# A change to a kernel

A Trainium2 kernel in raw Bass. Each change is traced through the code before it is run; then its result is given, and at the end why.

## The inputs

From the reference program:

~~~python
D_MODEL = 2048
BATCH = 1
SEQ = 256
DEPTH = 2
HEAD_DIM = 128
GRID_W = 64
BLOCK = 128
EPS = 1e-6
A_HEADS = 8
NA_ROWS = 8
NA_COLS = 16
B_Q_HEADS = 8
B_KV_HEADS = 2
AXIAL_THETA = 10000.0
C_Q_HEADS = 12
C_KV_HEADS = 4
C_WINDOW = 128
C_SIDE_BLOCKS = -(-C_WINDOW // BLOCK)
D_DILATIONS = ((128, 1), (512, 4), (2048, 16))
D_GROUPS = len(D_DILATIONS)
D_SLOTS = 4
D_Q_HEADS = D_GROUPS * D_SLOTS
ROPE_THETA = 500000.0
ROPE_DIMS = HEAD_DIM // 4
FFN_HIDDEN = ((-(-8 * D_MODEL // 3)) + 255) // 256 * 256
N_EVEN = (DEPTH + 1) // 2
N_ODD = DEPTH // 2
AB_IN = (3 * A_HEADS + B_Q_HEADS + 2 * B_KV_HEADS) * HEAD_DIM
AB_OUT = (A_HEADS + B_Q_HEADS) * HEAD_DIM
CD_IN = (C_Q_HEADS + 2 * C_KV_HEADS + D_Q_HEADS + 2 * D_SLOTS) * HEAD_DIM
CD_OUT = (C_Q_HEADS + D_SLOTS) * HEAD_DIM
kernel_name = "hybrid_natten_axial_window_dilated_encoder"
_drawn_inputs = setup_inputs
def setup_inputs(seed: int = 0) -> dict:
    key = jax.random.key(seed)
    ks = jax.random.split(key, 20)
    nrm = lambda k, shape, sc: jax.random.normal(k, shape, jnp.float32) * sc
    gain = lambda k, shape: 1.0 + 0.05 * jax.random.normal(k, shape, jnp.float32)
    return {
        "x": nrm(ks[0], (BATCH, SEQ, D_MODEL), 1.0),
        "attn_norm": gain(ks[1], (DEPTH, D_MODEL)),
        "ffn_norm": gain(ks[2], (DEPTH, D_MODEL)),
        "ab_w_in": nrm(ks[3], (N_EVEN, D_MODEL, AB_IN), D_MODEL ** -0.5),
        "ab_w_out": nrm(ks[4], (N_EVEN, AB_OUT, D_MODEL), AB_OUT ** -0.5),
        "a_q_norm": gain(ks[5], (N_EVEN, HEAD_DIM)),
        "a_k_norm": gain(ks[6], (N_EVEN, HEAD_DIM)),
        "a_rpb": nrm(ks[7], (N_EVEN, A_HEADS, 2 * NA_ROWS - 1, 2 * NA_COLS - 1), 0.5),
        "b_q_norm": gain(ks[8], (N_EVEN, HEAD_DIM)),
        "b_k_norm": gain(ks[9], (N_EVEN, HEAD_DIM)),
        "cd_w_in": nrm(ks[10], (N_ODD, D_MODEL, CD_IN), D_MODEL ** -0.5),
        "cd_w_out": nrm(ks[11], (N_ODD, CD_OUT, D_MODEL), CD_OUT ** -0.5),
        "c_q_norm": gain(ks[12], (N_ODD, HEAD_DIM)),
        "c_k_norm": gain(ks[13], (N_ODD, HEAD_DIM)),
        "c_sink": nrm(ks[14], (N_ODD, C_Q_HEADS), 0.5),
        "d_q_norm": gain(ks[15], (N_ODD, HEAD_DIM)),
        "d_k_norm": gain(ks[16], (N_ODD, HEAD_DIM)),
        "w_gate": nrm(ks[17], (DEPTH, D_MODEL, FFN_HIDDEN), D_MODEL ** -0.5),
        "w_up": nrm(ks[18], (DEPTH, D_MODEL, FFN_HIDDEN), D_MODEL ** -0.5),
        "w_down": nrm(ks[19], (DEPTH, FFN_HIDDEN, D_MODEL), FFN_HIDDEN ** -0.5),
    }
def setup_inputs(seed=0):
    import zlib
    import numpy as np
    out = dict(_drawn_inputs(seed))
    spreads = {}
    factors = {'attn_norm': 2.739,
     'a_q_norm': 5.45,
     'a_k_norm': 6.192,
     'b_q_norm': 8.0,
     'b_k_norm': 8.0,
     'c_q_norm': 8.0,
     'c_k_norm': 8.0,
     'c_sink': 8.0,
     'd_q_norm': 8.0,
     'd_k_norm': 8.0}
    for name, (base, spread) in spreads.items():
        noise = np.random.default_rng([zlib.crc32(name.encode()), seed]).standard_normal(out[name].shape)
        drawn = base * np.exp(spread * noise) if base else spread * noise
        out[name] = __import__('jax').numpy.asarray(drawn.astype(out[name].dtype))
    for name, factor in factors.items():
        out[name] = (out[name] * factor).astype(out[name].dtype)
    return out
~~~

## The kernel

This version passes the check below. Parts that the changes do not touch are left out, as marked.

~~~python
from contextlib import ExitStack
import concourse.bass as bass
from concourse import mybir
F32 = mybir.dt.float32
F32R = mybir.dt.float32r
BF16 = mybir.dt.bfloat16
ALU = mybir.AluOpType
ACT = mybir.ActivationFunctionType
AX = mybir.AxisListType
P = 128
SEQ = 256
TOK = SEQ // P
D_MODEL = 2048
FFN = 5632
DH = 128
N = 512
KC = D_MODEL // P
HC = FFN // P
XT = D_MODEL // N
HT = FFN // N
EPS = 1e-6
SCALE = DH ** -0.5
RING = 4
LEAD = RING - 1
UC = 2
KU = KC // UC
DOWN_UNITS = [(k, 2) for k in range(0, 20, 2)] + [(k, 1) for k in range(20, 24)] + [(k, 2) for k in range(24, HC, 2)]
DU = len(DOWN_UNITS)
assert DU % RING == 0 and KU % RING == 0 and sum(n for _, n in DOWN_UNITS) == HC
AB_TILES = [(8, "kv_b", 0), (6, "q_b", 0), (7, "q_b", 4), (0, "q_a", 0), (2, "k_a", 0), (4, "v_a", 0),
            (1, "q_a", 4), (3, "k_a", 4), (5, "v_a", 4)]
CD_TILES = [(8, "k_d", 0), (5, "q_d", 0), (6, "q_d", 4), (7, "q_d", 8), (3, "k_c", 0), (4, "v_c", 0),
            (0, "q_c", 0), (1, "q_c", 4), (2, "q_c", 8), (9, "v_d", 0)]
AB_ITEMS = ([("b", h, 25 + 3 * h, 30 + 3 * h, 32 + 3 * h) for h in range(8)]
            + [("a", h, t, t + 4, t + 6) for h, t in enumerate((50, 53, 56, 59, 72, 73, 74, 75))])
CD_ITEMS = ([("d", s, 43 + 4 * s, 48 + 4 * s, pv) for s, pv in enumerate((82, 83, 84, 87))]
# ... lines 37 to 39 left out
AB_CHUNKS = list(range(8, 16)) + list(range(8))
CD_CHUNKS = list(range(8)) + list(range(12, 16)) + list(range(8, 12))
CHUNK_OF = {"a": 0, "b": 8, "c": 0, "d": 12}
MASK_OF = {"c": 0, "d": 1}
OUT_UNITS = [(n, k) for half in range(2) for n in range(2) for k in range(4 * half, 4 * half + 4)]
OUT_UNITS += [(n, k) for n in range(2, XT) for k in range(KU)]
OUT_END = [max(i for i, (tile, _) in enumerate(OUT_UNITS) if tile == n) for n in range(XT)]
PAIR_UNITS = 2 * KU
# ... lines 48 to 85 left out
    def exp_tick(self, n):
        kind, _, at, *_ = self.items[n]
        return at + (3 if kind == "d" else 2)
    def qk_tick(self, p, after):
        return KU * (p + 1) + after
    def raw_stage(self, p):
        return 3 * (self.qk_rank[p] % 2)
    def block_tick(self, p):
        kind = self.tiles[p][1]
        return self.qk_tick(p, {"q_a": 1, "q_c": 1, "k_c": 3, "k_d": 3}.get(kind, 2))
    def tile_of(self, kind, head):
        for p, (_, k, h0) in enumerate(self.tiles):
            if k == kind and h0 <= head < h0 + 4:
                return p
        raise KeyError((kind, head))
# ... lines 101 to 105 left out
    for layer, (tiles, items, chunks) in enumerate(((AB_TILES, AB_ITEMS, AB_CHUNKS), (CD_TILES, CD_ITEMS, CD_CHUNKS))):
# ... lines 107 to 122 left out
    def __init__(self, eng, sem):
        self.eng, self.sem, self.n = eng, sem, 0
    def then(self, ins):
        self.n += 1
        ins.then_inc(self.sem, 1)
        self.eng.wait_ge(self.sem, self.n)
def encoder(nc, x, attn_gain, ffn_gain, ab_w_in, ab_w_out, a_gain, a_bias, b_gain, cd_w_in, cd_w_out,
            cd_gain, cd_gain_rot, sink, w_gate, w_up, w_down, ident, ident16, masks, axial, partial, out):
    ph, mixers, n_units = plan()
    with ExitStack() as ctx:
        def sb(name, shape, dt=F32, c=ctx):
            return c.enter_context(nc.sbuf_tensor(name, shape, dt))
        def sem(name):
            return ctx.enter_context(nc.semaphore(name))
        psum = ctx.enter_context(nc.psum_tensor("psum", [P, 8, N], F32))
        ACC = [psum[:, 0:2, :], psum[:, 2:4, :]]
        SCORES = 2
        TBANK = 5
        OBANK = 7
        ident_sb = sb("ident_sb", [P, P])
# ... lines 143 to 164 left out
        x_res = sb("x_res", [P, TOK, D_MODEL])
# ... lines 166 to 170 left out
        stage = [sb(f"stage{k}", [P, TOK, N]) for k in range(4)]
# ... lines 172 to 199 left out
            cd_pt = sb("cd_pt", [P, 2, TOK, SEQ], c=cd)
            partial_sb = sb("partial_sb", [P, 4, 2, TOK, 32], c=cd)
            cd_gain_sb = sb("cd_gain_sb", [P, 4, DH], c=cd)
        ht_hi = sb("ht_hi", [P, HC, SEQ], F32R)
        ht_lo = sb("ht_lo", [P, HC, SEQ], F32R)
        cd_rot_sb = sb("cd_rot_sb", [P, 4, 2, 32])
        x_loaded = [sem(f"x_loaded{j}") for j in range(XT)]
        ident_loaded = sem("ident_loaded")
        const_loaded = sem("const_loaded")
        const2_loaded = sem("const2_loaded")
        cd_const_loaded = sem("cd_const_loaded")
        bias_loaded = [sem(f"bias_loaded{k}") for k in range(2)]
        w_loaded = [sem(f"w_loaded{s}") for s in range(RING)]
        hi_ready = sem("hi_ready")
        lo_ready = sem("lo_ready")
# ... lines 215 to 246 left out
        def t_bank(f):
            return psum[:, TBANK + f % 2, :].rearrange("p (c t) -> p c t", c=2)
        def wait_read(eng, *fills):
            for f in fills:
                eng.wait_ge(t_read[f % 2], f // 2 + 1)
        def o_bank():
            return psum[:, OBANK, 0:SEQ]
        def heads_of(s, n):
            return s[:, :, 0:n * DH].rearrange("p t (h d) -> p t h d", d=DH)
        def keys_tensor(kind):
            return {"kv_b": kt_b, "k_a": kt_a, "k_c": kt_c, "k_d": kt_d}[kind]
        def query_tile(kind, h0):
            return {"q_b": qt_b, "q_a": qt_a, "q_c": qt_c, "q_d": qt_d}[kind][:, h0 // 4]
        def query(kind, h, tok):
            return {"a": qt_a, "b": qt_b, "c": qt_c, "d": qt_d}[kind][:, h // 4, tok, h % 4, :]
        def keys(kind, h):
            kt = {"a": kt_a, "b": kt_b, "c": kt_c, "d": kt_d}[kind]
            return kt[:, h // 4, :, :, h % 4, :].rearrange("p a t i -> p t a i")
        def query_scale(m, kind, h):
            return q_scale[:, m.scale_rank[m.tile_of("q_" + kind, h)], :, h % 4]
        def landed_chunk(c):
            return land_sb[:, :, :, c, :].rearrange("p a t i -> p t a i")
        def pt_of(layer, n):
            if layer == 0:
                return ab_pt[:, n % 2]
            return d_pt[:, n] if n < 4 else cd_pt[:, n % 2]
        def residual_use(layer, name, n):
            p = ph[name, layer]
            if name == "down":
                return 0, n + p["a"]
            return (1, p["b"]) if n == 1 else (0, p["a"] + max(n - 1, 0))
        def residual_units(layer, name, n):
            p = ph[name, layer]
            return p["u"] + (OUT_END[n] + 1 if name == "out" else (n + 1) * DU)
        def wait_residual(eng, layer, name, n):
            pair, use = residual_use(layer, name, n)
            eng.wait_ge(acc_free[pair], use * 2 + 2)
        def moved(name, n):
            return name == "out" and isinstance(n, int) and n < 2
        def turn_count(layer, name, n):
            return n + (ph[name, layer]["th"] - 2 * XT) // 2 + 1 - 2 * (layer + 1)
        def split_count(layer, name, half):
            return ph[name, layer]["th"] - 2 * XT + half + 1
        RES = {("out", 0): 0, ("down", 0): XT, ("out", 1): 2 * XT, ("down", 1): 3 * XT}
        LN_OF = {("out", 0): 1, ("down", 0): 2, ("out", 1): 3}
        GAIN_OF = [0, 2, 1, 3]
# ... lines 293 to 295 left out
        block_dram = nc.dram_tensor("block_dram", (P, 4, TOK * 4 * 32), F32, kind="Internal").ap()
        block = ctx.enter_context(nc.Block())
        @block.sync
        def _(sp):
            def load(u, slot, src, c0, n, cols, first=False):
                if not first:
                    sp.wait_ge(lo_ready, u - RING + 1)
                rows = src[c0 * P:(c0 + n) * P, cols].rearrange("(c p) n -> p c n", p=P)
                sp.dma_start(w_raw[:, slot, 0:n, :], rows).then_inc(w_loaded[slot], 16)
            def load_input(j):
                xv = x.rearrange("(t p) n -> p t n", p=P)
                sp.dma_start(x_res[:, :, j * N:(j + 1) * N], xv[:, :, j * N:(j + 1) * N]).then_inc(x_loaded[j], 16)
            def move_blocks(layer, v):
                m = mixers[layer]
                moves = [(m.block_tick(p) + RING + LEAD + 1, p) for p in m.qk_tiles]
                moves += [(KU * len(m.tiles) + OUT_END[n] + RING + LEAD + 1, None) for n in range(2)]
                for i, (at, p) in enumerate(moves):
                    move = m.move0 + i
                    kind = "residual" if p is None else m.tiles[p][1]
                    run = TOK * 32 * (2 if kind == "kv_b" else 4)
                    if v == at:
                        sp.wait_ge(blocks_ready, move + 1)
                        if move:
                            sp.wait_ge(landed, 64 * move)
                        sp.dma_start(block_dram[:, :, 0:run], turn_sb[:, :, 0:run]
                                     ).then_inc(blocks_out, 16)
                    if v == at + 1:
                        sp.wait_ge(blocks_out, 16 * (move + 1))
                        if kind[0] == "k":
                            dst = keys_tensor(kind)[:, m.tiles[p][2] // 4]
                        else:
                            dst = land_sb[:]
                            done = m.finish_rank[p] if p is not None else m.finished + len(m.finish_rank)
                            if done:
                                sp.wait_ge(qk_ready, done)
                            if i == len(moves) - 1:
                                sp.wait_ge(tile_split, split_count(layer, "out", 1))
                        dst = dst.rearrange("p a t c i -> p a (t c i)")
                        for b in range(4):
                            src = block_dram[:, b, 0:run].rearrange("(a j) x -> j a x", a=4)
                            sp.dma_start(dst[32 * b:32 * b + 32], src).then_inc(landed, 64 // 4)
            constants = [(axial_sb[:], axial, const2_loaded), (b_gain_sb[:], b_gain, const2_loaded),
                         (gain_a[:], a_gain, const2_loaded), (sink_sb[:], sink, const2_loaded),
                         (mask_sb[:], masks, const2_loaded), (ident16_sb[:], ident16, const2_loaded),
                         (gain_x[:, 2:4, :], ffn_gain, const2_loaded), (cd_rot_sb[:], cd_gain_rot, const2_loaded),
                         (bias_sb[:, 0], a_bias[0], bias_loaded[0]), (bias_sb[:, 1], a_bias[1], bias_loaded[1])]
            sp.dma_start(ident_sb[:], ident).then_inc(ident_loaded, 16)
            load_input(0)
            for layer in range(2):
                m = mixers[layer]
                for p, (col, _, _) in enumerate(m.tiles):
                    for k in range(KU):
                        u = ph["in", layer]["u"] + KU * p + k
                        if 1 <= u < XT:
                            load_input(u)
                        move_blocks(layer, KU * p + k)
                        load(u, k % RING, w_in[layer], UC * k, UC, slice(col * N, col * N + N), first=u < RING)
                        if RING <= u < RING + len(constants) // 2:
                            for dst, src, loaded in constants[2 * (u - RING):2 * (u - RING) + 2]:
                                sp.dma_start(dst, src).then_inc(loaded, 16)
                for i, (n, k) in enumerate(OUT_UNITS):
                    move_blocks(layer, KU * len(m.tiles) + i)
                    load(ph["out", layer]["u"] + i, i % RING, w_out[layer], m.chunks[UC * k], UC,
                         slice(n * N, n * N + N))
                with sp.Fori(0, HT) as i:
                    for half, w in enumerate((w_gate[layer], w_up[layer])):
                        for k in range(KU):
                            load(i * (2 * KU) + (ph["up", layer]["u"] + half * KU + k), k % RING, w, UC * k, UC,
                                 bass.ds(i * N, N))
                with sp.Fori(0, XT) as n:
                    for k, (c0, nc_) in enumerate(DOWN_UNITS):
                        load(n * DU + (ph["down", layer]["u"] + k), k % RING, w_down[layer], c0, nc_, bass.ds(n * N, N))
        @block.tensor
        def _(pe):
            def unit(u, slot, hi, lo, chunks, pair, use, first, last):
                pe.wait_ge(lo_ready, u + 1)
                for tok in range(TOK):
                    if first:
                        pe.wait_ge(acc_free[pair], use * TOK + (tok + 1 - TOK)) if use_positive(use, tok) else None
                    ts = slice(tok * P, tok * P + P)
                    for c, chunk in enumerate(chunks):
                        acc = ACC[pair][:, tok, :]
                        nc.tensor.matmul(acc, hi[:, chunk, ts], w_hi[:, slot, c, :], start=first and c == 0, stop=False)
                        nc.tensor.matmul(acc, hi[:, chunk, ts], w_lo[:, slot, c, :], start=False, stop=False)
                        end = last and c == len(chunks) - 1
                        mm = nc.tensor.matmul(acc, lo[:, chunk, ts], w_hi[:, slot, c, :], start=False, stop=end)
                    if last and tok == 0:
                        mm.then_inc(acc_done[pair], 1)
                mm.then_inc(unit_used, 1)
            def use_positive(use, tok):
                return not isinstance(use, int) or use > 0
            def wait_t_free(f):
                if f >= 2:
                    wait_read(pe, f - 2)
            def transposes(src, bank):
                for c in range(2):
                    for tok in range(TOK):
                        mm = nc.tensor.transpose(t_bank(bank)[:, c, tok * P:tok * P + P], src(c, tok), ident_sb[:])
                mm.then_inc(t_full, 1)
            def attention(layer, t):
                m = mixers[layer]
                for n, (kind, h, _, at, _) in enumerate(m.items):
                    if t == at:
                        f = m.fill["p", n]
                        pe.wait_ge(probs_ready, m.head0 + n + 1)
                        pe.wait_ge(t_read[0], XT + f)
                        slot = 0 if kind == "d" else n % 3
                        transposes(lambda kt, qt: probs[:, slot, qt, kt * P:kt * P + P], 0)
                for n in m.pv:
                    kind, h, _, _, at = m.items[n]
                    if t == at:
                        r = m.pv_rank[n]
                        pe.wait_ge(t_read[0], XT + m.fill["p", n] + 1)
                        vt = {"a": v_a, "b": v_b, "c": v_c, "d": v_d}[kind]
                        vh = {"a": h, "b": h // 4, "c": h // 3, "d": h}[kind]
                        vp = {"a": m.tile_of("v_a", h) if kind == "a" else 0, "b": 0,
                              "c": m.v_tiles[0], "d": m.v_tiles[-1]}[kind]
                        pe.wait_ge(acc_free[0], TOK * (ph["in", layer]["a"] + vp + 1))
                        if m.head0 + r:
                            pe.wait_ge(ot_ready, m.head0 + r)
                        for kt in range(TOK):
                            mm = nc.tensor.matmul(o_bank(), vt[:, kt, vh * DH:vh * DH + DH],
                                                  pt_of(layer, n)[:, kt, :], start=kt == 0, stop=kt == TOK - 1)
                        mm.then_inc(o_full, 1)
                for n, (kind, h, at, *_) in enumerate(m.items):
                    if t == at:
                        need = {"a": ("k_a", h), "b": ("q_b", h), "c": ("q_c", h), "d": ("q_d", 8 + h)}[kind]
                        p = m.tile_of(*need)
                        pe.wait_ge(qk_ready, m.finish_rank[p] + 1)
                        if kind in "cd" and n in (0, 4):
                            pe.wait_ge(const2_loaded, CONST2)
                        for what, count in m.bank_waits[n].items():
                            pe.wait_ge({"biased": biased, "exp_done": exp_done}[what], count)
                        for g, b in enumerate(m.banks[n]):
                            qh = 4 * g + h
                            kh = {"a": h, "b": h // 4, "c": h // 3, "d": h}[kind]
                            for tok in range(TOK):
                                dst = psum[:, SCORES + b, tok * SEQ:tok * SEQ + SEQ]
                                if kind in "cd":
                                    nc.tensor.matmul(dst, ident16_sb[:], mask_sb[:, MASK_OF[kind] + g, tok, :],
                                                     start=True, stop=False)
                                mm = nc.tensor.matmul(dst, query(kind, qh, tok), keys(kind, kh),
                                                      start=kind in "ab", stop=True)
                        mm.then_inc(l_full, 1)
            def input_transposes(j):
                pe.wait_ge(x_loaded[j], 16)
                for half in range(2):
                    wait_t_free(2 * j + half)
                    transposes(lambda c, tok: x_res[:, tok, (4 * j + 2 * half + c) * P:(4 * j + 2 * half + c + 1) * P],
                               half)
            pe.wait_ge(ident_loaded, 16)
            input_transposes(0)
            for layer in range(2):
                m, pi, po, pu, pd = mixers[layer], *(ph[s, layer] for s in ("in", "out", "up", "down"))
                for p in range(len(m.tiles)):
                    for k in range(KU):
                        t = KU * p + k
                        if layer == 0 and p == 0 and k % 2 == 0 and k // 2 + 1 < XT:
                            input_transposes(k // 2 + 1)
                        if p == 0:
                            if layer == 0:
                                wait_read(pe, k)
                            else:
                                pe.wait_ge(tile_split, split_count(0, "down", k))
                        unit(pi["u"] + t, k % RING, xt_hi, xt_lo, (2 * k, 2 * k + 1), 0, pi["a"] + p, k == 0, k == KU - 1)
                        attention(layer, t)
                for i, (n, k) in enumerate(OUT_UNITS):
                    chunks = m.chunks[2 * k:2 * k + 2]
                    if n == 0:
                        ready = max(m.pv_rank[j] for j, (kind, h, *_) in enumerate(m.items) if CHUNK_OF[kind] + h in chunks)
                        pe.wait_ge(ot_ready, m.head0 + ready + 1)
                    pair, use = residual_use(layer, "out", n)
                    unit(po["u"] + i, i % RING, ht_hi, ht_lo, chunks, pair, use, k == 0, k == KU - 1)
                    if i < PAIR_UNITS:
                        attention(layer, KU * len(m.tiles) + i)
                def up_tile(i, first):
                    for half in range(2):
                        for k in range(KU):
                            if first and half == 0:
                                pe.wait_ge(tile_split, split_count(layer, "out", k))
                            unit(i * (2 * KU) + (pu["u"] + half * KU + k), k % RING, xt_hi, xt_lo, (2 * k, 2 * k + 1),
                                 half, i + (pu["a"] if half == 0 else pu["b"]), k == 0, k == KU - 1)
                up_tile(0, True)
                with pe.Fori(0, HT - 1) as j:
                    up_tile(j + 1, False)
                def down_tile(n, first):
                    for k, (c0, nch) in enumerate(DOWN_UNITS):
                        if first:
                            pe.wait_ge(tile_split, split_count(layer, "up", (c0 + nch - 1) // 2))
                        unit(n * DU + (pd["u"] + k), k % RING, ht_hi, ht_lo, range(c0, c0 + nch), 0, n + pd["a"],
                             k == 0, k == DU - 1)
# ... lines 487 to 490 left out
        def _(act):
            def split(u, slot, n=UC, ring_full=True):
                act.wait_ge(w_loaded[slot], loads(u, slot))
                if ring_full:
                    act.wait_ge(unit_used, u - RING + 1)
                nc.scalar.activation(w_hi[:, slot, 0:n, :], w_raw[:, slot, 0:n, :], ACT.Copy).then_inc(hi_ready, 1)
            def loads(u, slot):
                if isinstance(u, int):
                    return 16 * (u // RING + 1)
                return u * (16 // RING) + 16 - (16 // RING) * slot
            def tok_done(pair, tok, uses, units):
                if tok == 0:
                    act.wait_ge(acc_done[pair], uses)
                else:
                    act.wait_ge(unit_used, units)
            def fill_to_xt(f_count, bank, chunk, gain, gain_col):
                act.wait_ge(t_full, f_count)
                for c in range(2):
                    ins = nc.scalar.activation(chunk_of(xt_hi, chunk, c), t_bank(bank)[:, c, :], ACT.Copy,
                                               scale=gain_of(gain, gain_col, c))
                ins.then_inc(t_hi, 1)
            def chunk_of(t, chunk, c):
                return t[:, bass.ds(chunk + c, 1), :].rearrange("p c t -> p (c t)")
            def gain_of(gain, col, c):
                return gain_x[:, gain, bass.ds(col + c, 1)]
            def residual_ssq(layer, name, n):
                wait_residual(act, layer, name, n)
                act.wait_ge(ssq_done, n + XT * LN_OF[name, layer])
                for tok in range(TOK):
                    ins = nc.scalar.activation(stage[2][:, tok, :], stage[0][:, tok, :], ACT.Square,
                                               accum_out=ssq[:, tok, bass.ds(n, 1)])
                ins.then_inc(ssq_done, 1)
            def residual_hi(layer, name, n):
                gain = GAIN_OF[LN_OF[name, layer]]
                if moved(name, n):
                    act.wait_ge(landed, 64 * (mixers[layer].move0 + len(mixers[layer].qk_tiles) + n + 1))
                else:
                    act.wait_ge(turned, turn_count(layer, name, n))
                for half in range(2):
                    for c in range(2 * half, 2 * half + 2):
                        if moved(name, n):
                            dst = xt_hi[:, n * 4 + c, :].rearrange("p (t a i) -> p t a i", t=TOK, a=4)
                            src = landed_chunk(c)
                        else:
                            dst, src = chunk_of(xt_hi, n * 4, c), turn_sb[:, c, :]
                        ins = nc.scalar.activation(dst, src, ACT.Copy, scale=gain_of(gain, n * 4, c))
                    ins.then_inc(t_hi, 1)
            def store(n):
                dst = out.rearrange("(t p) n -> p t n", p=P)
                for tok in range(TOK):
                    act.wait_ge(acc_free[0], n * 2 + (2 * ph["down", 1]["a"] + tok + 1))
                    act.dma_start(dst[:, tok, bass.ds(n * N, N)], stage[0][:, tok, :]).then_inc(stored, 16)
            def silu(layer, i):
                pu = ph["up", layer]
                for tok in range(TOK):
                    tok_done(0, tok, i + (pu["a"] + 1), i * (2 * KU) + (pu["u"] + KU))
                    ins = nc.scalar.activation(stage[0][:, tok, :], ACC[0][:, tok, :], ACT.Silu,
                                               scale=rstd[:, 2 * layer + 1, tok:tok + 1])
                    ins.then_inc(acc_free[0], 1)
            def hidden_hi(layer, i):
                act.wait_ge(turned, turn_count(layer, "up", i))
                for half in range(2):
                    nc.scalar.activation(ht_hi[:, bass.ds(i * 4 + 2 * half, 2), :], turn_sb[:, 2 * half:2 * half + 2, :],
                                         ACT.Copy).then_inc(t_hi, 1)
            def evacuate(layer, p):
                m, pi = mixers[layer], ph["in", layer]
                _, kind, h0 = m.tiles[p]
                if p == 0:
                    act.wait_ge(rstd_ready, 2 * layer + 1)
                    act.wait_ge(x_stored, RES["out", layer] + 1)
                raw = stage[m.raw_stage(p)] if kind[0] in "qk" else None
                if kind[0] in "qk" and m.qk_rank[p] > 1:
                    act.wait_ge(blocks_ready, m.move0 + m.qk_rank[p] - 1)
                for tok in range(TOK):
                    tok_done(0, tok, pi["a"] + p + 1, pi["u"] + KU * (p + 1))
                    scale = rstd[:, 2 * layer, tok:tok + 1]
                    acc = ACC[0][:, tok, :]
                    if kind == "kv_b":
                        nc.scalar.activation(v_b[:, tok, :], acc[:, 2 * DH:], ACT.Copy, scale=scale)
                        nc.scalar.activation(raw[:, tok, 0:2 * DH], acc[:, 0:2 * DH], ACT.Copy,
                                             scale=scale).then_inc(acc_free[0], 1)
                    elif kind[0] == "v":
                        dst = {"v_a": v_a, "v_c": v_c, "v_d": v_d}[kind][:, tok, h0 * DH:h0 * DH + N]
                        nc.scalar.activation(dst, acc, ACT.Copy, scale=scale).then_inc(acc_free[0], 1)
                    else:
                        nc.scalar.activation(raw[:, tok, :], acc, ACT.Copy, scale=scale).then_inc(acc_free[0], 1)
            def attention(layer, t):
# ... lines 578 to 616 left out
                for n, (kind, h, at, *_) in enumerate(m.items):
                    if t == m.exp_tick(n):
# ... lines 619 to 621 left out
                        for tok in range(TOK):
                            bias, den = negmax[:, s, tok:tok + 1], denom[:, s, tok:tok + 1]
                            if kind == "d":
                                src = psum[:, SCORES:SCORES + 3, tok * SEQ:tok * SEQ + SEQ]
                                ins = nc.scalar.activation(probs[:, :, tok, :], src, ACT.Exp, bias=bias, scale=SCALE,
                                                           accum_out=den)
# ... lines 628 to 630 left out
                            else:
                                src = psum[:, SCORES + banks[0], tok * SEQ:tok * SEQ + SEQ]
                                ins = nc.scalar.activation(probs[:, n % 3, tok, :], src, ACT.Exp, bias=bias,
                                                           scale=query_scale(m, kind, h)[:, tok:tok + 1], accum_out=den)
                        if kind == "c":
                            ins = nc.scalar.activation(sinkexp[:, s, :], negmax[:, s, :], ACT.Exp, bias=sink_sb[:, h:h + 1])
                        ins.then_inc(exp_done, 1)
                        if kind == "a" and h + 2 < 8:
                            act.dma_start(bias_sb[:, h % 2], a_bias[h + 2]).then_inc(bias_loaded[h % 2], 16)
            act.dma_start(gain_x[:, 0:2, :], attn_gain).then_inc(const_loaded, 16)
            act.wait_ge(const_loaded, CONST)
            nc.scalar.activation(table_warm[:], gain_x[:, 0, 0:1], ACT.Exp, scale=0.0)
            def input_hi(j):
                for half in range(2):
                    fill_to_xt(2 * j + half + 1, half, 4 * j + 2 * half, 0, 4 * j + 2 * half)
            def input_ssq(j):
                act.wait_ge(x_loaded[j], 16)
                if j:
                    act.wait_ge(ssq_done, j)
                for tok in range(TOK):
                    ins = nc.scalar.activation(stage[2][:, tok, :], x_res[:, tok, j * N:(j + 1) * N], ACT.Square,
                                               accum_out=ssq[:, tok, j:j + 1])
                ins.then_inc(ssq_done, 1)
            for layer in range(2):
                m, pi, po, pu, pd = mixers[layer], *(ph[s, layer] for s in ("in", "out", "up", "down"))
                for p in range(len(m.tiles)):
                    for k in range(KU):
                        u = pi["u"] + KU * p + k
                        if k == LEAD and p:
                            evacuate(layer, p - 1)
                        if layer == 0 and p == 0 and k % 2 == 0:
                            input_hi(k // 2)
                        split(u, k % RING, ring_full=u >= RING)
                        if layer == 0 and p == 0 and k % 2 == 1:
                            input_ssq(k // 2)
                        attention(layer, KU * p + k - LEAD)
                        if layer == 1 and p == 0 and k == LEAD + 3:
                            residual_hi(0, "down", XT - 1)
                        if layer == 1 and p == 0 and k == LEAD + 2:
                            residual_ssq(0, "down", XT - 1)
                            act.wait_ge(unit_used, pi["u"])
# ... lines 672 to 684 left out
                def up_tile(i, first):
                    for half in range(2):
                        for k in range(KU):
# ... lines 688 to 697 left out
                            if not first and half == 0 and k == LEAD + 3:
                                hidden_hi(layer, i - 1)
                up_tile(0, True)
                with act.Fori(0, HT - 1) as j:
                    up_tile(j + 1, False)
                def down_tile(n, first):
                    for k, (_, nch) in enumerate(DOWN_UNITS):
# ... lines 705 to 713 left out
                        elif k == LEAD + 1:
                            store(n - 1)
                down_tile(0, True)
                with act.Fori(0, XT - 1) as j:
                    down_tile(j + 1, False)
            store(XT - 1)
            act.wait_ge(stored, 16 * TOK * (XT + 1))
        @block.vector
        def _(dve):
            step = Steps(dve, dve_step)
            def split(u, slot, n=UC):
                dve.wait_ge(hi_ready, u + 1)
                nc.vector.tensor_tensor(w_lo[:, slot, 0:n, :], w_raw[:, slot, 0:n, :],
                                        w_hi[:, slot, 0:n, :].bitcast(F32), ALU.subtract).then_inc(lo_ready, 1)
            def tok_done(pair, tok, uses, units):
                if tok == 0:
                    dve.wait_ge(acc_done[pair], uses)
                else:
                    dve.wait_ge(unit_used, units)
            def fill_to_xt(hi_count, bank, chunk, gain, gain_col):
                dve.wait_ge(t_hi, hi_count)
                for c in range(2):
                    hi = xt_hi[:, bass.ds(chunk + c, 1), :].rearrange("p c t -> p (c t)")
                    lo = xt_lo[:, bass.ds(chunk + c, 1), :].rearrange("p c t -> p (c t)")
                    ins = nc.vector.scalar_tensor_tensor(out=lo, in0=t_bank(bank)[:, c, :],
                                                         scalar=gain_x[:, gain, bass.ds(gain_col + c, 1)],
                                                         in1=hi.bitcast(F32), op0=ALU.mult, op1=ALU.subtract)
                ins.then_inc(t_read[bank], 1)
            def residual_add(layer, name, n):
                if (name, layer) == ("down", 1):
                    dve.wait_ge(x_stored, RES[name, layer] + 1)
                    dve.wait_ge(stored, n * (16 * TOK) + 16 * TOK)
                else:
                    dve.wait_ge(x_stored, n + (RES[name, layer] + 1))
                    dve.wait_ge(ssq_done, n + XT * LN_OF[name, layer])
                if name == "out" and isinstance(n, int) and 1 <= n <= 2:
                    dve.wait_ge(blocks_ready, mixers[layer].move0 + len(mixers[layer].qk_tiles) + n)
                pair, use = residual_use(layer, name, n)
                for tok in range(TOK):
                    tok_done(pair, tok, use + 1, residual_units(layer, name, n))
                    ins = nc.vector.tensor_tensor(stage[0][:, tok, :], ACC[pair][:, tok, :],
                                                  x_res[:, tok, bass.ds(n * N, N)], ALU.add)
                    ins.then_inc(acc_free[pair], 1)
# ... lines 757 to 771 left out
            def residual_blocks(layer, n):
                m = mixers[layer]
                wait_residual(dve, layer, "out", n)
                blocks(m.move0 + len(m.qk_tiles) + n, stage[0], 4)
# ... lines 776 to 795 left out
            def mean_square(ln):
                dve.wait_ge(ssq_done, XT * (ln + 1))
                nc.vector.tensor_reduce(msq[:], ssq[:], AX.X, ALU.add).then_inc(msq_ready, 1)
            def hidden(layer, i):
                pu = ph["up", layer]
                dve.wait_ge(acc_free[0], i * 2 + (2 * pu["a"] + 2))
                for tok in range(TOK):
                    tok_done(1, tok, i + (pu["b"] + 1), (i + 1) * (2 * KU) + pu["u"])
                    ins = nc.vector.scalar_tensor_tensor(out=stage[1][:, tok, :], in0=ACC[1][:, tok, :],
                                                         scalar=rstd[:, 2 * layer + 1, tok:tok + 1],
                                                         in1=stage[0][:, tok, :], op0=ALU.mult, op1=ALU.mult)
                    ins.then_inc(acc_free[1], 1)
            def hidden_lo(layer, i):
                dve.wait_ge(turned, turn_count(layer, "up", i))
                for half in range(2):
                    dve.wait_ge(t_hi, i * 2 + (ph["up", layer]["th"] + half + 1))
                    cs = bass.ds(i * 4 + 2 * half, 2)
                    ins = nc.vector.tensor_tensor(ht_lo[:, cs, :], turn_sb[:, 2 * half:2 * half + 2, :],
                                                  ht_hi[:, cs, :].bitcast(F32), ALU.subtract)
                    ins.then_inc(tile_split, 1)
# ... lines 816 to 829 left out
            def rotate_partial(which, dst, n1, n0, n2):
                cos = partial_sb[:, which, 0].unsqueeze(2).broadcast_to([P, TOK, 4, 32])
                nc.vector.tensor_tensor(n1, n2, cos, ALU.mult)
                for s in range(2):
                    sin = partial_sb[:, which, 1, :, 16 * s:16 * s + 16].unsqueeze(2).broadcast_to([P, TOK, 4, 16])
                    ins = nc.vector.tensor_tensor(n0[:, :, :, 16 * s:16 * s + 16], n2[:, :, :, 16 - 16 * s:32 - 16 * s],
                                                  sin, ALU.mult)
                step.then(ins)
                step.then(nc.vector.tensor_tensor(dst, n0, n1, ALU.add))
# ... lines 839 to 849 left out
            def head_squares(layer, q, nh):
                dve.wait_ge(sq_ready, mixers[layer].qk0 + q + 1)
                if mixers[layer].qk0 + q:
                    dve.wait_ge(hrstd_ready, TOK * (mixers[layer].qk0 + q))
                for tok in range(TOK):
                    nc.vector.tensor_reduce(head_ssq[:, tok:tok + 1, 0:nh], heads_of(stage[1], nh)[:, tok:tok + 1], AX.X,
                                            ALU.add).then_inc(hssq_ready, 1)
            def scale_heads(layer, q, dst, src):
                nh = dst.shape[2]
                for tok in range(TOK):
                    dve.wait_ge(hrstd_ready, TOK * (mixers[layer].qk0 + q) + tok + 1)
                    r = head_rstd[:, tok, 0:nh].unsqueeze(2).broadcast_to([P, nh, DH])
                    ins = nc.vector.tensor_tensor(dst[:, tok], src[:, tok], r, ALU.mult)
                step.then(ins)
# ... lines 864 to 915 left out
            def attention(layer, t):
# ... lines 917 to 930 left out
                for n, (kind, h, at, *_) in enumerate(m.items):
                    s = n % 4
                    if t == at + 1:
# ... lines 934 to 957 left out
                        else:
                            b = m.banks[n][0]
                            src = psum[:, SCORES + b, :].rearrange("p (t k) -> p t k", t=TOK)
                            step.then(nc.vector.tensor_reduce(rowmax[:, s], src, AX.X, ALU.max))
                        if kind == "d":
# ... lines 963 to 977 left out
                        step.then(nc.vector.reciprocal(rdenom[:, s], denom[:, s]))
                        slot = 0 if kind == "d" else n % 3
                        for tok in range(TOK):
                            ins = nc.vector.tensor_scalar(probs[:, slot, tok, :], probs[:, slot, tok, :],
                                                          rdenom[:, s, tok:tok + 1], None, ALU.mult)
                        ins.then_inc(probs_ready, 1)
            def input_lo(j):
                for half in range(2):
                    fill_to_xt(2 * j + half + 1, half, 4 * j + 2 * half, 0, 4 * j + 2 * half)
            for layer in range(2):
                m, pi, po, pu, pd = mixers[layer], *(ph[s, layer] for s in ("in", "out", "up", "down"))
                for p in range(len(m.tiles)):
                    for k in range(KU):
                        if layer == 1 and p == 0 and k == LEAD - 1:
                            residual_add(0, "down", XT - 1)
                        if layer == 0 and p == 0 and k % 2 == 0:
                            input_lo(k // 2)
                        split(pi["u"] + KU * p + k, k % RING)
                        if layer == 0 and p == 0 and k == KU - 1:
                            mean_square(0)
                        attention(layer, KU * p + k - LEAD)
                        if layer == 1 and p == 0 and LEAD - 1 <= k < LEAD + 3:
                            turn(0, "down", XT - 1, k - LEAD + 1)
                        if layer == 0 and p == 1 and k == 0:
                            dve.wait_ge(const2_loaded, CONST2)
# ... lines 1003 to 1075 left out
        def _(pool):
            step = Steps(pool, pool_step)
            step.then(nc.gpsimd.memset(minus_half[:], -0.5))
            nc.gpsimd.sem_inc(x_stored, 1)
            nc.gpsimd.sem_inc(stored, 16 * TOK)
            def norm_rstd(ln):
                pool.wait_ge(msq_ready, ln + 1)
                step.then(nc.gpsimd.tensor_scalar(msq_eps[:], msq[:], 1.0 / D_MODEL, EPS, ALU.mult, ALU.add))
                nc.gpsimd.tensor_tensor(rstd[:, ln], msq_eps[:], minus_half[:, 0:TOK], ALU.pow).then_inc(rstd_ready, 1)
            def head_rstds(layer):
                m = mixers[layer]
                for q, p in enumerate(m.qk_tiles):
                    nh = 2 if m.tiles[p][1] == "kv_b" else 4
                    for tok in range(TOK):
                        pool.wait_ge(hssq_ready, TOK * (m.qk0 + q) + tok + 1)
                        mean, eps, dst = 1.0 / DH, EPS, head_rstd[:, tok, 0:nh]
                        if p in m.scale_rank:
                            mean, eps, dst = 1.0, DH * EPS, q_scale[:, m.scale_rank[p], tok]
                        step.then(nc.gpsimd.tensor_scalar(head_eps[:, tok, 0:nh], head_ssq[:, tok, 0:nh], mean, eps,
                                                          ALU.mult, ALU.add))
                        nc.gpsimd.tensor_tensor(dst, head_eps[:, tok, 0:nh], minus_half[:, 0:nh],
                                                ALU.pow).then_inc(hrstd_ready, 1)
            def keep_residual(layer, name):
                if name == "out":
                    for n in range(XT):
                        wait_residual(pool, layer, name, n)
                        nc.gpsimd.tensor_copy(x_res[:, :, n * N:n * N + N], stage[0][:]).then_inc(x_stored, 1)
                    return
                with pool.Fori(0, XT) as n:
                    wait_residual(pool, layer, name, n)
                    nc.gpsimd.tensor_copy(x_res[:, :, bass.ds(n * N, N)], stage[0][:]).then_inc(x_stored, 1)
            norm_rstd(0)
            head_rstds(0)
            keep_residual(0, "out")
            norm_rstd(1)
            keep_residual(0, "down")
            norm_rstd(2)
            head_rstds(1)
            keep_residual(1, "out")
            norm_rstd(3)
def rope_tables(pos, dims, theta):
    import numpy as np
    half = dims // 2
    inv = np.exp((-np.log(theta) * np.arange(half) * (2.0 / dims))).astype(np.float32)
    ang = (pos.astype(np.float32)[:, None] * inv[None, :]).astype(np.float32).astype(np.float64)
    cos, sin = np.cos(ang), np.sin(ang)
    return (np.concatenate([cos, cos], 1).astype(np.float32), np.concatenate([-sin, sin], 1).astype(np.float32))
def kernel(**inputs):
# ... lines 1124 to 1128 left out
    cols, rows_n, kr, win = 64, SEQ // 64, min(8, SEQ // 64), 16
    pos = np.arange(SEQ)
    def bcast(v):
        return np.ascontiguousarray(np.broadcast_to(v[None], (P,) + v.shape))
    def by_partition(t):
        return np.ascontiguousarray(np.moveaxis(t.reshape(TOK, P, *t.shape[1:]), 0, 1))
# ... lines 1135 to 1176 left out
    for name, v in arrays.items():
        feeds[f"in_{name}"] = np.ascontiguousarray(v)
        args.append(nc.dram_tensor(f"in_{name}", v.shape, mb.dt.from_np(v.dtype), kind="ExternalInput").ap())
    out = nc.dram_tensor("out", (SEQ, D_MODEL), mb.dt.float32, kind="ExternalOutput").ap()
# ... lines 1181 to 1184 left out
~~~

## The check

Each version is built for the chip and then run in the instruction-level simulator with its race detector on. The run must end, and the outputs must be finite and agree with the reference within bounds. A version can fail by a data race, a semaphore race, a deadlock, NaN or inf, wrong values, a read of memory that it has not written, or a refusal by the build. The simulator fills memory that was never written with NaN and refuses most reads of bytes that still belong to an earlier tile.

## Change 1, to the kernel above

~~~diff
--- before.py
+++ after.py
@@ -26,6 +26,7 @@
 KU = KC // UC
 DOWN_UNITS = [(k, 2) for k in range(0, 20, 2)] + [(k, 1) for k in range(20, 24)] + [(k, 2) for k in range(24, HC, 2)]
 DU = len(DOWN_UNITS)
+WARM = 10
 assert DU % RING == 0 and KU % RING == 0 and sum(n for _, n in DOWN_UNITS) == HC
 AB_TILES = [(8, "kv_b", 0), (6, "q_b", 0), (7, "q_b", 4), (0, "q_a", 0), (2, "k_a", 0), (4, "v_a", 0),
             (1, "q_a", 4), (3, "k_a", 4), (5, "v_a", 4)]
@@ -203,8 +204,9 @@
         ht_hi = sb("ht_hi", [P, HC, SEQ], F32R)
         ht_lo = sb("ht_lo", [P, HC, SEQ], F32R)
         cd_rot_sb = sb("cd_rot_sb", [P, 4, 2, 32])
-        x_loaded = [sem(f"x_loaded{j}") for j in range(XT)]
+        x_loaded = [sem(f"x_loaded{h}") for h in range(KU)]
         ident_loaded = sem("ident_loaded")
+        warm_ready = sem("warm_ready")
         const_loaded = sem("const_loaded")
         const2_loaded = sem("const2_loaded")
         cd_const_loaded = sem("cd_const_loaded")
@@ -302,9 +304,10 @@
                     sp.wait_ge(lo_ready, u - RING + 1)
                 rows = src[c0 * P:(c0 + n) * P, cols].rearrange("(c p) n -> p c n", p=P)
                 sp.dma_start(w_raw[:, slot, 0:n, :], rows).then_inc(w_loaded[slot], 16)
-            def load_input(j):
+            def load_input(h):
+                cols = slice(h * UC * P, (h + 1) * UC * P)
                 xv = x.rearrange("(t p) n -> p t n", p=P)
-                sp.dma_start(x_res[:, :, j * N:(j + 1) * N], xv[:, :, j * N:(j + 1) * N]).then_inc(x_loaded[j], 16)
+                sp.dma_start(x_res[:, :, cols], xv[:, :, cols]).then_inc(x_loaded[h], 16)
             def move_blocks(layer, v):
                 m = mixers[layer]
                 moves = [(m.block_tick(p) + RING + LEAD + 1, p) for p in m.qk_tiles]
@@ -339,14 +342,13 @@
                          (mask_sb[:], masks, const2_loaded), (ident16_sb[:], ident16, const2_loaded),
                          (gain_x[:, 2:4, :], ffn_gain, const2_loaded), (cd_rot_sb[:], cd_gain_rot, const2_loaded),
                          (bias_sb[:, 0], a_bias[0], bias_loaded[0]), (bias_sb[:, 1], a_bias[1], bias_loaded[1])]
-            sp.dma_start(ident_sb[:], ident).then_inc(ident_loaded, 16)
             load_input(0)
             for layer in range(2):
                 m = mixers[layer]
                 for p, (col, _, _) in enumerate(m.tiles):
                     for k in range(KU):
                         u = ph["in", layer]["u"] + KU * p + k
-                        if 1 <= u < XT:
+                        if 1 <= u < KU:
                             load_input(u)
                         move_blocks(layer, KU * p + k)
                         load(u, k % RING, w_in[layer], UC * k, UC, slice(col * N, col * N + N), first=u < RING)
@@ -437,27 +439,30 @@
                                 mm = nc.tensor.matmul(dst, query(kind, qh, tok), keys(kind, kh),
                                                       start=kind in "ab", stop=True)
                         mm.then_inc(l_full, 1)
-            def input_transposes(j):
-                pe.wait_ge(x_loaded[j], 16)
-                for half in range(2):
-                    wait_t_free(2 * j + half)
-                    transposes(lambda c, tok: x_res[:, tok, (4 * j + 2 * half + c) * P:(4 * j + 2 * half + c + 1) * P],
-                               half)
+            def input_transposes(h):
+                pe.wait_ge(x_loaded[h], 16)
+                wait_t_free(h)
+                transposes(lambda c, tok: x_res[:, tok, (2 * h + c) * P:(2 * h + c + 1) * P], h % 2)
+            pe.wait_ge(warm_ready, 1)
+            blank = stage[3][:, 0, :].bitcast(BF16)
+            for _ in range(WARM):
+                nc.tensor.matmul(psum[:, OBANK, :], blank[:, 0:P], blank[:, 0:N], start=True, stop=True)
             pe.wait_ge(ident_loaded, 16)
             input_transposes(0)
+            input_transposes(1)
             for layer in range(2):
                 m, pi, po, pu, pd = mixers[layer], *(ph[s, layer] for s in ("in", "out", "up", "down"))
                 for p in range(len(m.tiles)):
                     for k in range(KU):
                         t = KU * p + k
-                        if layer == 0 and p == 0 and k % 2 == 0 and k // 2 + 1 < XT:
-                            input_transposes(k // 2 + 1)
                         if p == 0:
                             if layer == 0:
                                 wait_read(pe, k)
                             else:
                                 pe.wait_ge(tile_split, split_count(0, "down", k))
                         unit(pi["u"] + t, k % RING, xt_hi, xt_lo, (2 * k, 2 * k + 1), 0, pi["a"] + p, k == 0, k == KU - 1)
+                        if layer == 0 and p == 0 and k + 2 < KU:
+                            input_transposes(k + 2)
                         attention(layer, t)
                 for i, (n, k) in enumerate(OUT_UNITS):
                     chunks = m.chunks[2 * k:2 * k + 2]
@@ -637,14 +642,15 @@
                         ins.then_inc(exp_done, 1)
                         if kind == "a" and h + 2 < 8:
                             act.dma_start(bias_sb[:, h % 2], a_bias[h + 2]).then_inc(bias_loaded[h % 2], 16)
+            act.dma_start(ident_sb[:], ident).then_inc(ident_loaded, 16)
             act.dma_start(gain_x[:, 0:2, :], attn_gain).then_inc(const_loaded, 16)
             act.wait_ge(const_loaded, CONST)
             nc.scalar.activation(table_warm[:], gain_x[:, 0, 0:1], ACT.Exp, scale=0.0)
-            def input_hi(j):
-                for half in range(2):
-                    fill_to_xt(2 * j + half + 1, half, 4 * j + 2 * half, 0, 4 * j + 2 * half)
+            def input_hi(h):
+                fill_to_xt(h + 1, h % 2, 2 * h, 0, 2 * h)
             def input_ssq(j):
-                act.wait_ge(x_loaded[j], 16)
+                for h in (2 * j, 2 * j + 1):
+                    act.wait_ge(x_loaded[h], 16)
                 if j:
                     act.wait_ge(ssq_done, j)
                 for tok in range(TOK):
@@ -658,11 +664,15 @@
                         u = pi["u"] + KU * p + k
                         if k == LEAD and p:
                             evacuate(layer, p - 1)
-                        if layer == 0 and p == 0 and k % 2 == 0:
-                            input_hi(k // 2)
+                        if u == 0:
+                            input_hi(0)
                         split(u, k % RING, ring_full=u >= RING)
-                        if layer == 0 and p == 0 and k % 2 == 1:
-                            input_ssq(k // 2)
+                        if u == 0:
+                            input_hi(1)
+                        if layer == 0 and p == 0 and k >= 2:
+                            input_hi(k)
+                        if layer == 0 and 7 <= u < 7 + XT:
+                            input_ssq(u - 7)
                         attention(layer, KU * p + k - LEAD)
                         if layer == 1 and p == 0 and k == LEAD + 3:
                             residual_hi(0, "down", XT - 1)
@@ -721,6 +731,7 @@
         @block.vector
         def _(dve):
             step = Steps(dve, dve_step)
+            nc.vector.memset(stage[3][:, 0, :], 0.0).then_inc(warm_ready, 1)
             def split(u, slot, n=UC):
                 dve.wait_ge(hi_ready, u + 1)
                 nc.vector.tensor_tensor(w_lo[:, slot, 0:n, :], w_raw[:, slot, 0:n, :],
@@ -981,19 +992,22 @@
                             ins = nc.vector.tensor_scalar(probs[:, slot, tok, :], probs[:, slot, tok, :],
                                                           rdenom[:, s, tok:tok + 1], None, ALU.mult)
                         ins.then_inc(probs_ready, 1)
-            def input_lo(j):
-                for half in range(2):
-                    fill_to_xt(2 * j + half + 1, half, 4 * j + 2 * half, 0, 4 * j + 2 * half)
+            def input_lo(h):
+                fill_to_xt(h + 1, h % 2, 2 * h, 0, 2 * h)
             for layer in range(2):
                 m, pi, po, pu, pd = mixers[layer], *(ph[s, layer] for s in ("in", "out", "up", "down"))
                 for p in range(len(m.tiles)):
                     for k in range(KU):
                         if layer == 1 and p == 0 and k == LEAD - 1:
                             residual_add(0, "down", XT - 1)
-                        if layer == 0 and p == 0 and k % 2 == 0:
-                            input_lo(k // 2)
+                        if layer == 0 and p == 0 and k == 0:
+                            input_lo(0)
                         split(pi["u"] + KU * p + k, k % RING)
-                        if layer == 0 and p == 0 and k == KU - 1:
+                        if layer == 0 and p == 0 and k == 0:
+                            input_lo(1)
+                        if layer == 0 and p == 0 and k >= 2:
+                            input_lo(k)
+                        if layer == 0 and p == 1 and k == 3:
                             mean_square(0)
                         attention(layer, KU * p + k - LEAD)
                         if layer == 1 and p == 0 and LEAD - 1 <= k < LEAD + 3:
~~~

### Trace

1. The hunks, in order.
 - `WARM = 10`: a constant.
 - `x_loaded` grows from XT=4 to KU=8 semaphores; `warm_ready` is new.
 - `load_input(h)`: 256 columns of `x_res` per DMA, onto `x_loaded[h]`.
 - SP drops its `ident_sb` DMA; `load_input(u)` now runs for u = 1..7.
 - PE: `input_transposes(h)` does one fill; ten warm matmuls read `stage[3]` and write bank 7; fills 0 and 1 go up front, fill k+2 after `unit` k.
 - ACT: the `ident_sb` DMA moves here; `input_hi(h)` does one fill; `input_ssq` waits on two semaphores.
 - ACT loop: `input_hi(0)` before split 0, `input_hi(1)` after it, `input_hi(k)` after split k for k≥2, `input_ssq(u - 7)` at u = 7..10.
 - DVE: a memset of `stage[3][:, 0, :]`, incrementing `warm_ready`.
 - DVE loop: `input_lo` moves likewise; `mean_square(0)` moves from p 0, k 7 to p 1, k 3.

2. Input loads. h=0 covers columns 0:256, h=3 covers 768:1024, h=7 covers 1792:2048, so 8×256 = 2048 with no gap. Each semaphore receives 16 once. `load_input(0)` precedes the loop; u=1..7 issue the rest. The issue at u=5 sits behind `load(4)`, which waits `lo_ready` ≥ 1; that at u=7 sits behind `load(6)`, needing `lo_ready` ≥ 3. These come from splits 0 and 2, which need only weights and fills 0..2, whose x blocks were issued earlier. No cycle here. `plan` is left out; layer 0's first unit is taken as 0, as `first=u < RING` suggests.

3. Identity. `act.dma_start(ident_sb[:], ident).then_inc(ident_loaded, 16)` uses its own semaphore, and PE still runs `pe.wait_ge(ident_loaded, 16)` before its first transpose. The next ACT DMA uses `const_loaded`, so the two DMAs share no count. Moving the issuer leaves PE's wait intact.

4. Warm matmuls. `stage[3][:, 0, :]` is 512 fp32, viewed as 1024 bf16; columns 0:128 are stationary and 0:512 moving, all inside the 2 KiB per partition that the memset writes. PE waits `warm_ready` ≥ 1, and the memset carries that increment itself. The output is bank 7, 512 fp32, exactly one bank, the limit the Trainium skill's page on PSUM gives for a matmul output. Both operands are bf16 in SBUF.
 Does something later collide with these? `raw_stage` gives 0 to the first q/k tile and 3 to the second, so ACT's first write of `stage[3]` is the evacuation of tile 1, behind `acc_done[0]`. PE raises that long after the warm matmuls, and the skill's TensorE page says matmuls complete in program order. Bank 7's next writer is PE's own `o_bank()` with `start=kt == 0`; its reader follows `o_full`. The warm-up data reach no printed reader.

5. Transposes and fills. Fill h uses bank 5 + h%2. Fills 0 and 1 need no wait. After unit 0, fill 2 waits `t_read[0]` ≥ 1; unit 0 already waited `wait_read(pe, 0)`, the same count. After unit 3, fill 5 waits `t_read[1]` ≥ 2, met before unit 3. After unit 5, fill 7 waits `t_read[1]` ≥ 3. ACT reads a bank after `t_full` ≥ h+1, DVE after `t_hi` ≥ h+1, and PE rewrites it only after `t_read`. DVE may read fill h while ACT reads fill h+1, but those are different banks. Closed by `wait_t_free(h)`.

6. Loop order in tile 0. ACT: hi 0, split 0, hi 1, split 1, split 2, hi 2, split 3, hi 3, split 4 (needs `unit_used` ≥ 1), and so on. Unit 0 needs `lo_ready` ≥ 1 and lo fill 0; both exist. A middle trip: unit 4 needs fill 4, whose transpose follows unit 2; `input_hi(4)` follows split 4, which needs only unit 0. The last: split 7 needs unit 3, `input_hi(7)` needs the transpose after unit 5, unit 7 then runs. DVE's order matches: split k waits `hi_ready` ≥ k+1, then `input_lo(k)`. Tile 0 drains.

7. Sums of squares. At u=7 ACT does `input_ssq(0)`, waiting `x_loaded[0]` and `x_loaded[1]`; at u=8, 9, 10 come j=1, 2, 3, the last on `x_loaded[6]` and `[7]`. Each j waits `ssq_done` ≥ j, so `stage[2]` rewrites are ordered. After u=10, `ssq_done` is 4, what `mean_square(0)` wants with XT * (0 + 1).

8. The move of `mean_square(0)`. Who needs it, and when? Pool's `norm_rstd(0)` waits `msq_ready` ≥ 1 and then raises `rstd_ready` to 1. ACT's `evacuate(0, 0)` has `act.wait_ge(rstd_ready, 2 * layer + 1)`, that is 1. It is called by `if k == LEAD and p: evacuate(layer, p - 1)`, with LEAD = RING − 1 = 3, so at p=1, k=3, and that line stands before `split(u, k % RING, ...)` of the same trip. So ACT stops before split 11 until `rstd_ready` is 1.
 DVE at p=1, k=3: `split(pi["u"] + KU * p + k, k % RING)` is split 11 and comes first, opening with `dve.wait_ge(hi_ready, u + 1)`, that is 12. Only after it stands `if layer == 0 and p == 1 and k == 3: mean_square(0)`.
 `hi_ready` is raised by ACT's split alone in the printed code; at this point ACT has run splits 0..10, giving 11.

9. Can another line break this? The chain is ACT evacuate ← `rstd_ready` ← Pool ← `msq_ready` ← DVE `mean_square(0)` ← DVE split 11 ← `hi_ready` 12 ← ACT split 11 ← ACT evacuate. The printed producer of `msq_ready` is `mean_square`, and of `rstd_ready` is `norm_rstd`. Before the change, `mean_square(0)` ran at p=0, k=7, after split 7, when ACT was not yet held by `evacuate`; `input_ssq(3)` followed split 7 on ACT, so the chain ended. Parts of `attention` are left out, but its calls with t = KU + 3 − LEAD = 8 follow the split in the same trip on both engines, so they cannot run first. The cycle stands, independent of timing.

10. Remaining places. PE stalls next at unit 11 on `lo_ready` ≥ 12, and SP at load 15 on the same count, as consequences. Nothing found in steps 2 to 7 races or reads unwritten bytes before u=11.

11. Weighing. The one fault found is the circular wait between ACT and DVE at tile 1, k=3. It holds on every schedule and comes before any output is stored. A refusal of the bf16 view of `stage[3]` by the builder is a remote alternative. The forecast is a deadlock.

Verdict before the run: it deadlocks (chance of passing: 3 in 100).

### Result

The version deadlocked.

~~~text
DeadlockException: Deadlock detected!
simulate(): machine quiescent with 64 timeline(s) still parked — deadlock:
  core 0 I-11821: parked on SemWait { wait: SyncWait { sync_type: semaphore, id: 134, ant_name: Some("msq_ready"), wait_mode: sem_ge_imm, wait_value: Some(1), wait_reg: None }, receive_overhead_ns: 35 }
  core 0 I-1454: parked on SemWait { wait: SyncWait { sync_type: semaphore, id: 124, ant_name: Some("acc0_free"), wait_mode: sem_ge_imm, wait_value: Some(1), wait_reg: None }, receive_overhead_ns: 29 }
[cut]
~~~

## Trying a fix

Steps 8 and 9 found this cycle. `msq_ready` ≥ 1 is Pool's wait in `norm_rstd(0)`. `acc0_free` ≥ 1 is PE's wait at unit 8, tile 1's first, since 1*2 + (0+1-2) = 1, held by the missing evacuation. The message is cut after these two.

~~~diff
--- before.py
+++ after.py
@@ -1008,5 +1008,5 @@
                         if layer == 0 and p == 0 and k >= 2:
                             input_lo(k)
-                        if layer == 0 and p == 1 and k == 3:
+                        if layer == 0 and p == 1 and k == 2:
                             mean_square(0)
                         attention(layer, KU * p + k - LEAD)
~~~

DVE now runs `mean_square(0)` after split 10, which needs `hi_ready` ≥ 11. ACT reaches `input_ssq(3)` right after its split 10, so `ssq_done` gets to 4 before ACT enters `evacuate(0, 0)`. Split 10 needs `unit_used` ≥ 7, and units 0..7 need no evacuation. No count changes. A second fault hidden behind u=11, in the `stage[3]` or bank 7 reuse or in left-out lines, is the remaining risk, and looks small. Chance of passing: 90 in 100.

The patched version passed the check.

The pass confirms that `mean_square(0)` after split 10 ends the cycle; the patched version was not run on a chip. The patch cures the fault. It gives up one trip of the later placement and keeps the rest of the change; the printed code shows no second place to mend. The cause takes `acc0_free` as the name of `acc_free[0]` and `pi["a"]` as 0, both from left-out lines, so its reading of that entry is likely, not proven.

## Why change 1 failed

The deciding rule is that a wait must not stand, in its engine's program order, ahead of work that the producer of its signal needs first. It follows from the order of the printed lines. Before the change, `mean_square(0)` stood at tile 0, k == 7, behind split 7, and ACT still had splits 8, 9 and 10 to run before the evacuation.

A chip would hang too (not run): the Trainium skill's page on debugging hangs names unsatisfiable semaphore waits as a cause, and its TensorE page makes ACT and DVE queues strict FIFO.

The trace in hindsight. The forecast was right, and by the true cause. Steps 8 and 9 decided it.

Step 10 is false where it says "PE stalls next at unit 11 on `lo_ready` ≥ 12". Unit 8 is first in tile 1 and waits on `acc_free[0]`, which no evacuation has yet raised, so PE stops there, with `pi["a"]` taken as 0. SP's count at load 15, 15 − 4 + 1 = 12, is right. Step 2 overstates a need: split 2 stands before fill 2 on both ACT and DVE, so `lo_ready` ≥ 3 needs only fills 0 and 1; its finding of no cycle is unaffected.

The unit origin in step 2 and the ranks in step 4 rested on left-out lines. The patched version passes with the warm matmuls, identity move and reordered fills unchanged, so the check finds no fault in them together; none was tested alone.

To carry over. When a producer call is moved later in one engine's loop, follow its signal to the consumer on the other engine and check, trip by trip, that the consumer does not stand before work that the moved call now needs first, here ACT's split 11.
